# Recurrent, pooling and cross-attention mixer with top-4 mixture-of-experts feed-forward

A Trainium2 kernel in raw Bass, and a series of changes to it. Each change is traced through the code, then its result is given.

The kernel runs in three phases, and in each one the sync, scalar and vector engines, joined by gpsimd and the tensor engine in the first two, run their own instruction streams, ordered by semaphores. The mixer phase projects normalised rows, runs the recurrent, pooling and cross-attention branches, and has gpsimd scatter token lists for the 32 experts into `table`. The expert phase loops over units of up to 256 tokens: the sync engine loads six weight chunks per unit into the three slots of `raw`, the scalar and vector engines split each chunk into `w_hi` and `w_lo`, and the tensor engine accumulates chunk `c` in up to two of the banks 0 to 3 of `ps`. `evacuate(c)` on the vector engine adds the biases and raises `acc_free`, gpsimd applies `swiglu`, and `hT_hi` and `hT_lo` carry the transposed hidden values to the two down chunks. gpsimd then accumulates `y` into `acc` under the semaphore `added`, and the final phase normalises those rows.

## The inputs

The reference program's inputs, by name, type and shape:

~~~text
x: float32 [1, 1024, 1024]
mem: float32 [1, 256, 1024]
norm_mix_g: float32 [1, 1024]
w_in: float32 [1, 1024, 1536]
conv_w: float32 [1, 4, 512]
conv_b: float32 [1, 512]
w_rg_a: float32 [1, 8, 64, 64]
b_rg_a: float32 [1, 512]
w_rg_i: float32 [1, 8, 64, 64]
b_rg_i: float32 [1, 512]
lru_lambda: float32 [1, 512]
w_pool: float32 [1, 4, 64, 64]
pool_scale: float32 [1, 256]
mem_norm_g: float32 [1, 1024]
w_mem_kv: float32 [1, 1024, 512]
w_out: float32 [1, 1024, 1024]
norm_ffn_g: float32 [1, 1024]
w_router: float32 [1, 1024, 32]
b_router: float32 [1, 32]
w_gu: float32 [1, 32, 1024, 2048]
b_gu: float32 [1, 32, 2048]
w_down: float32 [1, 32, 1024, 1024]
b_down: float32 [1, 32, 1024]
final_norm_g: float32 [1024]
~~~

## The kernel

This version passes the check below. Parts that the changes do not touch are left out, as marked.

~~~python
import concourse.bass as bass
import numpy as np
from concourse import mybir
from contextlib import ExitStack
F32 = mybir.dt.float32
F32R = mybir.dt.float32r
I32 = mybir.dt.int32
U32 = mybir.dt.uint32
ALU = mybir.AluOpType
ACT = mybir.ActivationFunctionType
AX = mybir.AxisListType
P = 128
SEQ, D = 1024, 1024
TT, KT = SEQ // P, D // P
HALF = 512
N_MEM = 256
MT = N_MEM // P
D_RNN, D_POOL, D_XATTN = 512, 256, 256
D_IN = 2 * D_RNN + D_POOL + D_XATTN
RT, PT_ = D_RNN // P, D_POOL // P
CONV = 4
POOL_WINDOWS = (2, 4, 8, 16)
PAD = max(POOL_WINDOWS)
HEADS, HD = 4, 64
E, TOPK = 32, 4
FF = D
EPS = 1e-6
LRU_C = 8.0
SWIGLU_ALPHA, SWIGLU_LIMIT = 1.702, 7.0
UNIT = 256
CAP = SEQ
UNITS_PER_E = CAP // UNIT
DUMP = P
ROWS = SEQ + DUMP
GU_CH, DN_CH = 4, 2
CH = GU_CH + DN_CH
RAW = 3
HALFK = KT // 2
V_CONVW, V_CONVB, V_BA, V_BI, V_LAM, V_PS, V_GMIX, V_GMEM, V_N = 0, 16, 20, 24, 28, 32, 34, 42, 50
def hold(eng, sem, value, held):
    eng.wait_ge(sem, value)
    eng.sem_inc(held, 1)
def ring_value(item, slots):
    return 16 * (item // slots + 1)
def mixer_phase(nc, dram, scratch, shared):
    ctx = ExitStack()
    with ctx:
        def sb(name, shape, dt=F32):
            return ctx.enter_context(nc.sbuf_tensor(name, shape, dt))
        def sem(name):
            return ctx.enter_context(nc.semaphore(name))
        raw, utab, ps = shared["raw"], shared["utab"], shared["ps"]
        def bank(i, n=1):
            return ps[:, i:i + n, :]
# ... lines 55 to 61 left out
        def c_tile(i):
            if i < 3:
                return region_c[:, i * (PAD + SEQ):(i + 1) * (PAD + SEQ)]
            o = 3 * (PAD + SEQ) + (i - 3) * SEQ
            return region_c[:, o:o + SEQ]
# ... lines 67 to 133 left out
        NORMED = TT + MT
        NPROJ = D_IN // P
        PROJ = [c for r in range(RT) for c in (r, RT + r)] + list(range(2 * RT, NPROJ))
        block = ctx.enter_context(nc.Block("mixer"))
        @block.sync
        def _(sp):
            def load_rows(item):
                if item < TT or item >= NORMED:
                    t = item if item < TT else item - NORMED
                    src = dram["x"][0, t * P:(t + 1) * P, :]
                else:
                    src = dram["mem"][0, (item - TT) * P:(item - TT + 1) * P, :]
                sp.dma_start(rows[:, item % 3, :], src).then_inc(rows_in[item % 3], 16)
            def load_w_in(n):
                c = PROJ[n]
                sp.dma_start(w_in_sb[:, n % 3, :, :],
                             dram["w_in"][0].rearrange("(k p) n -> p k n", p=P)[:, :, c * P:(c + 1) * P])\
                    .then_inc(w_in_in[n % 3], 16)
            for item in range(3):
                load_rows(item)
            load_w_in(0)
            for item in range(3, NORMED):
                sp.wait_ge(xT_ready, item - 2)
                load_rows(item)
                if item == 4:
                    load_w_in(1)
                if item == 6:
                    load_w_in(2)
            sp.dma_start(w_kv_sb, dram["w_mem_kv"][0].rearrange("(k p) n -> p k n", p=P)).then_inc(kv_in, 16)
            for n in range(3, NPROJ):
                sp.wait_ge(proj_ready, 2 * (n - 2))
                load_w_in(n)
                if n == 3:
                    for item in range(NORMED, NORMED + 3):
                        sp.wait_ge(xT_ready, item - 2)
                        load_rows(item)
                if n >= 4 and n < 4 + RAW:
                    load_gu_chunk(sp, dram, shared, 0, n - 4)
            sp.wait_ge(proj_ready, 2 * NPROJ)
            sp.dma_start(w_out_sb, dram["w_out"][0].rearrange("(k p) n -> p k n", p=P)).then_inc(wout_in, 16)
            sp.wait_ge(rnn_done, RT)
            sp.dma_start(g2_row, dram["norm_ffn_g"][0:1, :].broadcast_to([P, D])).then_inc(gain_in, 16)
            for t in range(TT):
                sp.wait_ge(h2_done, t + 1)
                sp.dma_start(scratch["acc"][t * P:(t + 1) * P, :], x2[t % 2]).then_inc(stored[t % 2], 16)
                sp.dma_start(scratch["h2"][t * P:(t + 1) * P, :], h2[t % 2]).then_inc(stored[t % 2], 16)
                if t + 3 < TT:
                    sp.wait_ge(x2_done, t + 1)
                    load_rows(NORMED + t + 3)
            for i in range(2):
                sp.wait_ge(stored[i], 32 * (TT // 2))
            sp.wait_ge(zero_out, 32)
            sp.wait_ge(scattered, 16 * TT * TOPK)
        @block.gpsimd
        def _(pool):
# ... lines 189 to 221 left out
            for first, n, w in maps:
                pairs = w.rearrange("(c two) i j -> two i c j", two=2)
                pool.dma_start(blockdiag[0:HD, first:first + n, 0:HD], pairs[0]).then_inc(bd_in, 16)
                pool.dma_start(blockdiag[HD:P, first:first + n, HD:P], pairs[1]).then_inc(bd_in, 16)
            pool.memset(r_pad, 0.0).then_inc(zero_set, 1)
            pool.memset(i_pad[:, 0:PAD], 0.0).then_inc(pads_zero, 1)
# ... lines 228 to 231 left out
            pool.wait_ge(zero_set, 3)
            pool.dma_start(scratch["acc"][SEQ:ROWS, :], r_pad[:, 0:D]).then_inc(zero_out, 16)
            pool.dma_start(scratch["h2"][SEQ:ROWS, :], r_pad[:, 0:D]).then_inc(zero_out, 16)
            pool.dma_start(scratch["table"].rearrange("(p s) w -> p s w", p=P), empty[:, :, :]).then_inc(table_set, 16)
            pool.dma_start(w_r_sb[:, :, :], dram["w_router"][0].rearrange("(k p) n -> p k n", p=P)).then_inc(router_in, 16)
            pool.dma_start(b_r_row[:, :], dram["b_router"][0:1, :].broadcast_to([P, E])).then_inc(router_in, 16)
            pool.wait_ge(table_set, 16)
            for t in range(TT):
                pool.wait_ge(slot_done, t + 1)
                for j in range(TOPK):
                    pool.indirect_dma_start(
                        out=scratch["table"], out_offset=bass.IndirectOffsetOnAxis(ap=sloti[:, t, j:j + 1], axis=0),
                        in_=entry[:, t, j, :], in_offset=None).then_inc(scattered, 16)
        @block.scalar
        def _(act):
# ... lines 247 to 256 left out
            act.wait_ge(lam_abs, 1)
            nc.scalar.activation(lam[:, 1, :], lam[:, 0, :], ACT.Exp, scale=-1.0).then_inc(lam_exp, 1)
            act.wait_ge(pads_zero, 2)
            act.wait_ge(zero_out, 32)
# ... lines 261 to 263 left out
            for c in range(RT):
# ... lines 265 to 285 left out
                nc.scalar.activation(r_f, bank(4, 2).rearrange("p b n -> p (b n)"), ACT.Sigmoid,
                                     bias=vec[:, V_BA + c:V_BA + c + 1]).then_inc(sig_done, 1)
                nc.scalar.activation(i_f, bank(6, 2).rearrange("p b n -> p (b n)"), ACT.Sigmoid,
                                     bias=vec[:, V_BI + c:V_BI + c + 1]).then_inc(sig_done, 1)
                act.wait_ge(sig_done, 2 * c + 1)
                nc.scalar.activation(a_t, r_f, ACT.Tanh, scale=lam[:, 7, c:c + 1]).then_inc(tanh_done, 1)
                act.wait_ge(neg_done, c + 1)
                nc.scalar.activation(r_f, r_f, ACT.Sqrt).then_inc(mult_done, 1)
# ... lines 294 to 309 left out
            for j in range(PT_):
                act.wait_ge(pool_ready, j + 1)
                nc.scalar.activation(mixedT[:, RT + j, :], bank(4 + 2 * j, 2).rearrange("p b n -> p (b n)"), ACT.Copy,
                                     scale=vec[:, V_PS + j:V_PS + j + 1]).then_inc(pool_done, 1)
            def probT_evac(t):
                act.wait_ge(pT_ready, t + 1)
                if t >= 2:
                    act.wait_ge(o_ready, t - 1)
                for b in range(2):
                    nc.scalar.activation(probT[:, t % 2, 2 * b:2 * b + 2, :, :],
                                         bank(b)[:, 0, :].rearrange("p (h c t) -> p h c t", h=2, c=MT), ACT.Copy)\
                        .then_inc(pT_done, 1)
            for t in range(TT):
                act.wait_ge(nmax_done, t + 1)
                if t >= 2:
                    act.wait_ge(pT_ready, t - 1)
                for h in range(HEADS):
                    at = 2 * (h % 2) + h // 2
                    nc.scalar.activation(prob[:, t % 2, h, :], ps[:, 4 + 2 * (t % 2) + h % 2, (h // 2) * N_MEM:(h // 2 + 1) * N_MEM],
                                         ACT.Exp, bias=mx[:, 1, at:at + 1], scale=HD ** -0.5,
                                         accum_out=mx[:, 2, h:h + 1]).then_inc(exp_done, 1)
                if t:
                    probT_evac(t - 1)
            probT_evac(TT - 1)
            def h2T_evac(t):
                act.wait_ge(h2T_ready, t + 1)
                if t >= 2:
                    act.wait_ge(logits_ready, t - 1)
                for b in range(2):
                    nc.scalar.activation(h2T[t % 2][:, 4 * b:4 * b + 4, :], bank(4 + b)[:, 0, :].rearrange("p (k t) -> p k t", k=4),
                                         ACT.Copy).then_inc(h2T_done, 1)
            def gate_exp(t):
                act.wait_ge(top_done, t + 1)
                nc.scalar.activation(gexp[:, :], top8[:, 0:TOPK], ACT.Exp, bias=small[:, 48:49],
                                     accum_out=small[:, 49:50]).then_inc(gexp_done, 1)
            act.wait_ge(rnn_done, RT)
            for t in range(TT):
# ... lines 347 to 360 left out
        def _(dve):
            steps = [0]
            def link(ins):
                steps[0] += 1
                ins.then_inc(dve_step, 1)
                dve.wait_ge(dve_step, steps[0])
            V = nc.vector
            def vector_columns():
                dve.wait_ge(vecT_ready, 1)
                V.tensor_copy(vec[:, :], bank(0)[:, 0, 0:V_N]).then_inc(vec_done, 1)
            def row_scale(s):
                dve.wait_ge(sd_done, s + 1)
                link(V.reciprocal(rs[:, s:s + 1], sd[:, s:s + 1]))
                V.tensor_scalar(rows[:, s % 3, :], rows[:, s % 3, :], rs[:, s:s + 1], None, ALU.mult).then_inc(xn_done, 1)
            def mean_square(s):
                dve.wait_ge(ss_done, s + 1)
                V.tensor_scalar(ms[:, s:s + 1], ss[:, s:s + 1], 1.0 / D, EPS, ALU.mult, ALU.add).then_inc(ms_done, 1)
# ... lines 378 to 408 left out
            link(V.scalar_tensor_tensor(t_, y, 0.0, p_, ALU.max, ALU.add))
            V.tensor_scalar(lam[:, 7, :], t_, -LRU_C / 2, None, ALU.mult).then_inc(lam_done, 1)
            dve.wait_ge(consts, 8)
            for j in range(PT_):
# ... lines 413 to 446 left out
            for j in range(PT_):
                dve.wait_ge(pu_done, 2 * j + 2)
                W = PAD + SEQ
# ... lines 450 to 469 left out
            def soft_max(t):
# ... lines 471 to 473 left out
                link(V.tensor_reduce(mx[:, 0, :], bank(4 + 2 * (t % 2), 2).rearrange("p b (h m) -> p (b h) m", h=2),
                                     AX.X, ALU.max))
                V.tensor_scalar(mx[:, 1, :], mx[:, 0, :], -(HD ** -0.5), None, ALU.mult).then_inc(nmax_done, 1)
                dve.wait_ge(exp_done, HEADS * (t + 1))
                link(V.reciprocal(mx[:, 3, :], mx[:, 2, :]))
                V.tensor_tensor(prob[:, t % 2], prob[:, t % 2], mx[:, 3, :].unsqueeze(2).broadcast_to([P, HEADS, N_MEM]),
                                ALU.mult).then_inc(prob_done, 1)
            def o_evac(t):
                dve.wait_ge(o_ready, t + 1)
                V.tensor_copy(mixedT[:, RT + PT_:KT, t * P:(t + 1) * P],
                              bank(2 + t % 2)[:, 0, 0:2 * P].rearrange("p (c t) -> p c t", c=2)).then_inc(o_done, 1)
# ... lines 485 to 506 left out
            def pick(t):
                dve.wait_ge(logits_ready, t + 1)
                link(V.tensor_tensor(logits[:, :], bank(6)[:, 0, 0:E], b_r_row[:, :], ALU.add))
                link(V.max(top8[:, :], logits[:, :]))
                V.tensor_scalar(small[:, 48:49], top8[:, 0:1], -1.0, None, ALU.mult).then_inc(top_done, 1)
                link(V.max_index(idx8[:, :], top8[:, :], logits[:, :]))
                link(V.tensor_copy(idxf[:, :], idx8[:, 0:TOPK]))
                link(V.tensor_tensor(onehot[:, :, :], iota_e[:, :].unsqueeze(1).broadcast_to([P, TOPK, E]),
                                     idxf[:, :].unsqueeze(2).broadcast_to([P, TOPK, E]), ALU.is_equal))
                V.tensor_reduce(mask[:, :], onehot[:, :, :].rearrange("p j e -> p e j"), AX.X, ALU.add).then_inc(mask_done, 1)
            def place(t):
                dve.wait_ge(gexp_done, t + 1)
                link(V.reciprocal(small[:, 50:51], small[:, 49:50]))
                link(V.tensor_scalar(entry[:, t, :, 1].bitcast(F32), gexp[:, :], small[:, 50:51], None, ALU.mult))
                link(V.tensor_copy(entry[:, t, :, 0], tokid[:, t:t + 1].broadcast_to([P, TOPK])))
                dve.wait_ge(rank_ready, t + 1)
                link(V.tensor_tensor(slotm[:, :], bank(7)[:, 0, 0:E], run[:, :], ALU.add))
                link(V.tensor_tensor(run[:, :], bank(7)[:, 0, E:2 * E], run[:, :], ALU.add))
                link(V.tensor_tensor(picked[:, :, :], onehot[:, :, :], slotm[:, :].unsqueeze(1).broadcast_to([P, TOPK, E]),
                                     ALU.mult))
                link(V.tensor_reduce(slotf[:, :], picked[:, :, :], AX.X, ALU.add))
                V.tensor_copy(sloti[:, t, :], slotf[:, :]).then_inc(slot_done, 1)
            dve.wait_ge(router_in, 32)
            dve.wait_ge(gain_in, 16)
# ... lines 531 to 566 left out
        def _(pe):
            T = nc.tensor
# ... lines 569 to 571 left out
            for s in range(NORMED):
# ... lines 573 to 575 left out
                for k in range(KT):
                    last = T.transpose(bank(4 + 2 * (s % 2) + k // 4)[:, 0, (k % 4) * P:(k % 4 + 1) * P],
                                       rows[:, s % 3, k * P:(k + 1) * P], ident[:, :])
                last.then_inc(xT_ready, 1)
            def project(n):
                pe.wait_ge(w_in_in[n % 3], ring_value(n, 3))
                for h in range(2):
# ... lines 583 to 585 left out
                    if n == 2 or n == 3:
                        pe.wait_ge(u_done if n == 2 else gelu_done, h + 1)
                    elif 4 <= n < 2 * RT + 2:
                        c = (n - 2) // 2
                        pe.wait_ge(u_done if n % 2 == 0 else gelu_done, 2 * c + h + 1)
                    elif n >= 2 * RT + 2:
                        pe.wait_ge(pu_done, 2 * (n - 2 * RT - 2) + h + 1)
                    for k in range(KT):
                        last = T.matmul(bank(2 * (n % 2) + h)[:, 0, :], w_in_sb[:, n % 3, k, :],
                                        xnT[:, k, h * HALF:(h + 1) * HALF], start=(k == 0), stop=(k == KT - 1))
                    last.then_inc(proj_ready, 1)
            def keys_values():
                pe.wait_ge(kv_in, 16)
# ... lines 599 to 603 left out
                for m in range(MT):
                    for k in range(KT):
                        last = T.matmul(bank(5)[:, 0, m * D_XATTN:(m + 1) * D_XATTN], memnT[:, k, m * P:(m + 1) * P],
                                        w_kv_sb[:, k, D_XATTN:2 * D_XATTN], start=(k == 0), stop=(k == KT - 1))
                last.then_inc(kv_ready, 1)
            def gates(c):
                pe.wait_ge(conv_done, c + 1)
# ... lines 611 to 615 left out
                for g in range(2):
                    for h in range(2):
                        last = T.matmul(bank(4 + 2 * g + h)[:, 0, :], blockdiag[:, g * RT + c, :],
                                        uc[:, h * HALF:(h + 1) * HALF], start=True, stop=True)
                last.then_inc(gates_ready, 1)
            for c in range(RT):
                project(2 * c)
# ... lines 623 to 626 left out
            def pool_map(j):
                pe.wait_ge(d_done, j + 1)
                if j == 0:
                    pe.wait_ge(sig_done, 2 * RT)
                for h in range(2):
                    last = T.matmul(bank(4 + 2 * j + h)[:, 0, :], blockdiag[:, 2 * RT + j, :],
                                    m_t[:, h * HALF:(h + 1) * HALF], start=True, stop=True)
                last.then_inc(pool_ready, 1)
            project(2 * RT)
            project(2 * RT + 1)
# ... lines 637 to 639 left out
            pool_map(1)
            def scores(t):
                if t < 2:
                    pe.wait_ge(pool_done, t + 1)
                    pe.wait_ge(q_done, 4)
                else:
                    pe.wait_ge(exp_done, HEADS * (t - 1))
                for h in range(HEADS):
                    half = slice((h % 2) * HD, (h % 2 + 1) * HD)
                    last = T.matmul(ps[:, 4 + 2 * (t % 2) + h % 2, (h // 2) * N_MEM:(h // 2 + 1) * N_MEM],
                                    qT[half, h // 2, t * P:(t + 1) * P], kT[half, h // 2, :], start=True, stop=True)
                last.then_inc(s_ready, 1)
            def attend(t):
                pe.wait_ge(prob_done, t + 1)
                if t:
                    pe.wait_ge(pT_done, 2 * t)
                for h in range(HEADS):
                    for m in range(MT):
                        o = ((h % 2) * MT + m) * P
                        last = T.transpose(bank(h // 2)[:, 0, o:o + P], prob[:, t % 2, h, m * P:(m + 1) * P], ident[:, :])
                last.then_inc(pT_ready, 1)
                pe.wait_ge(pT_done, 2 * (t + 1))
                if t >= 2:
                    pe.wait_ge(o_done, t - 1)
                for h in range(HEADS):
                    for m in range(MT):
                        last = T.matmul(ps[(h % 2) * HD:(h % 2 + 1) * HD, 2 + t % 2, (h // 2) * P:(h // 2 + 1) * P],
                                        v_sb[:, m, h * HD:(h + 1) * HD], probT[:, t % 2, h, m, :],
                                        start=(m == 0), stop=(m == MT - 1))
                last.then_inc(o_ready, 1)
            scores(0)
            for t in range(TT):
# ... lines 672 to 674 left out
            def out_project(t):
# ... lines 676 to 682 left out
                for k in range(KT):
                    for h in range(2):
                        last = T.matmul(bank(2 * (t % 2) + h)[:, 0, :], mixedT[:, k, t * P:(t + 1) * P],
                                        w_out_sb[:, k, h * HALF:(h + 1) * HALF], start=(k == 0), stop=(k == KT - 1))
                last.then_inc(out_ready, 1)
            def route(t):
                pe.wait_ge(h2_done, t + 1)
# ... lines 690 to 693 left out
                for k in range(KT):
                    last = T.transpose(bank(4 + k // 4)[:, 0, (k % 4) * P:(k % 4 + 1) * P],
                                       h2[t % 2][:, k * P:(k + 1) * P], ident[:, :])
                last.then_inc(h2T_ready, 1)
                pe.wait_ge(h2T_done, 2 * (t + 1))
                if t:
# ... lines 700 to 702 left out
                for k in range(KT):
                    last = T.matmul(bank(6)[:, 0, 0:E], h2T[t % 2][:, k, :], w_r_sb[:, k, :],
                                    start=(k == 0), stop=(k == KT - 1))
                last.then_inc(logits_ready, 1)
            def rank(t):
                pe.wait_ge(mask_done, t + 1)
                pe.wait_ge(consts, 8)
                if t:
                    pe.wait_ge(slot_done, t)
                T.matmul(bank(7)[:, 0, 0:E], lower[:, :], mask[:, :], start=True, stop=True)
                T.matmul(bank(7)[:, 0, E:2 * E], ones[:, :], mask[:, :], start=True, stop=True).then_inc(rank_ready, 1)
# ... lines 714 to 722 left out
            for i in range(4):
                last = T.matmul(bank(6)[0:1, 0, i * P:(i + 1) * P], ucol[:, 6 + i:7 + i], ident[:, :], start=True, stop=True)
            last.then_inc(utab_ready, 1)
def load_gu_chunk(sp, dram, shared, expert, c):
    w = dram["w_gu"][0, bass.ds(expert, 1)] if not isinstance(expert, int) else dram["w_gu"][0, expert:expert + 1]
    w = w.rearrange("a (k p) n -> p (a k) n", p=P)
    quarter = FF // GU_CH
    slot = shared["raw"][:, c % RAW, :, :]
    for g in range(2):
        lo = g * FF + c * quarter
        sp.dma_start(slot[:, :, g * quarter:(g + 1) * quarter], w[:, :, lo:lo + quarter])\
            .then_inc(shared["raw_in"][c % RAW], 16)
def load_down_chunk(sp, dram, shared, expert, c):
    w = dram["w_down"][0, bass.ds(expert, 1)].rearrange("a (k p) n -> p (a k) n", p=P)
    lo = (c - GU_CH) * HALF
    slot = shared["raw"][:, c % RAW, :, :]
    for g in range(2):
        ks = slice(g * HALFK, (g + 1) * HALFK)
        sp.dma_start(slot[:, ks, :], w[:, ks, lo:lo + HALF]).then_inc(shared["raw_in"][c % RAW], 16)
def expert_phase(nc, dram, scratch, shared):
    ctx = ExitStack()
    with ctx:
        def sb(name, shape, dt=F32):
            return ctx.enter_context(nc.sbuf_tensor(name, shape, dt))
        def sem(name):
            return ctx.enter_context(nc.semaphore(name))
# ... lines 749 to 774 left out
        Q = FF // GU_CH
        block = ctx.enter_context(nc.Block("experts"))
        def unit_value(eng, row, u, top):
            return eng.value_load(utab[0:1, bass.ds(u + row * P, 1)], min_val=0, max_val=top)
        def n_units(eng):
            return eng.value_load(utab[0:1, 3 * P:3 * P + 1], min_val=1, max_val=E + TOPK * SEQ // UNIT)
        @block.sync
        def _(sp):
            n = n_units(sp)
            def biases(expert, gu_part):
                if gu_part:
                    sp.dma_start(b_gu_row[:, :, :].rearrange("p g f -> p (g f)"),
                                 dram["b_gu"][0, bass.ds(expert, 1)].broadcast_to([P, 2 * FF])).then_inc(b_gu_in, 16)
                else:
                    sp.dma_start(b_dn_row[:, :], dram["b_down"][0, bass.ds(expert, 1)].broadcast_to([P, D]))\
                        .then_inc(b_dn_in, 16)
            first = unit_value(sp, 0, 0, E - 1)
            biases(first, True)
            with sp.Fori(0, n) as u:
                expert = unit_value(sp, 0, u, E - 1)
                after = unit_value(sp, 0, u + 1, E - 1)
                sp.wait_ge(acc_free, CH * u + 1)
                biases(expert, False)
                for m in range(RAW, RAW + CH):
                    hold(sp, lo_done, 2 * CH * u + 2 * (m - RAW + 1), held["sp"])
                    if m < GU_CH:
                        load_gu_chunk(sp, dram, shared, expert, m)
                    elif m < CH:
                        load_down_chunk(sp, dram, shared, expert, m)
                    else:
                        with sp.If(u + 1 < n):
                            if m == CH:
                                sp.wait_ge(acc_free, CH * u + GU_CH + 1)
                                biases(after, True)
                            load_gu_chunk(sp, dram, shared, after, m - CH)
        @block.gpsimd
        def _(pool):
            G = nc.gpsimd
            n = n_units(pool)
            pool.memset(ident[:, :], 0.0).then_inc(pool_step, 1)
            pool.wait_ge(pool_step, 1)
            pool.affine_select(out=ident[:, :], in_=ident[:, :], compare_op=ALU.not_equal, fill=1.0,
                               base=0, pattern=[[-1, P]], channel_multiplier=1).then_inc(id_done, 1)
            def load_list(dst, row0, signal):
                pool.dma_start(dst[:, :, :], scratch["table"][bass.ds(row0, UNIT), :]
                               .rearrange("(b p) w -> p b w", p=P)).then_inc(signal, 16)
            def gather():
                for b in range(2):
                    pool.indirect_dma_start(
                        out=x_rows[:, b, :], out_offset=None, in_=scratch["h2"],
                        in_offset=bass.IndirectOffsetOnAxis(ap=next_list[:, b, 0:1], axis=0)).then_inc(x_in, 16)
            for i in range(2):
                pool.dma_start(stand_in[:, :], scratch["table"][0:1, :]).then_inc(added, 16)
                pool.wait_ge(added, 16 * (i + 1))
            load_list(next_list, unit_value(pool, 1, 0, E * CAP - UNIT), next_in)
            pool.wait_ge(next_in, 16)
            gather()
            STEPS = 3 * GU_CH
            with pool.Fori(0, n) as u:
                row0 = unit_value(pool, 1, u, E * CAP - UNIT)
                row0_next = unit_value(pool, 1, u + 1, E * CAP - UNIT)
                two = unit_value(pool, 2, u, 1)
                hold(pool, added, 32 * u + 32, held["pool"])
                load_list(this_list, row0, this_in)
                hold(pool, x_in, 32 * (u + 1), held["pool"])
                load_list(next_list, row0_next, next_in)
                for c in range(GU_CH):
                    par = c % 2
                    hold(pool, acc_free, CH * u + c + 1 + 1, held["pool"])
                    def swiglu(nb, c=c, par=par):
                        gate, up = gu[:, par, 0:nb, 0:Q], gu[:, par, 0:nb, Q:2 * Q]
                        s = sg[:, par, 0:nb, :]
                        G.tensor_scalar(gate, gate, SWIGLU_LIMIT, None, ALU.min).then_inc(gmin_done, 1)
                        G.tensor_scalar(up, up, -SWIGLU_LIMIT, SWIGLU_LIMIT, ALU.max, ALU.min).then_inc(pool_step, 1)
                        hold(pool, pool_step, STEPS * u + 3 * c + 2, held["pool"])
                        G.tensor_scalar(up, up, 1.0, None, ALU.add).then_inc(pool_step, 1)
                        hold(pool, sig_done, GU_CH * u + c + 1, held["pool"])
                        G.tensor_tensor(gate, gate, s, ALU.mult).then_inc(pool_step, 1)
                        hold(pool, pool_step, STEPS * u + 3 * c + 4, held["pool"])
                        G.tensor_tensor(up, up, gate, ALU.mult).then_inc(h_done, 1)
# ... lines 855 to 859 left out
                        hold(pool, next_in, 16 * (u + 2), held["pool"])
                        hold(pool, xT_ready, KT // 2 * (u + 1), held["pool"])
                        gather()
                hold(pool, y_gated, DN_CH * (u + 1), held["pool"])
                with pool.If(two > 0):
                    pool.indirect_dma_start(
                        out=scratch["acc"], out_offset=bass.IndirectOffsetOnAxis(ap=this_list[:, 1, 0:1], axis=0),
                        in_=y[:, 1, :], in_offset=None, compute_op=ALU.add).then_inc(added, 16)
                with pool.Else():
                    pool.dma_start(stand_in[:, :], scratch["table"][0:1, :]).then_inc(added, 16)
                pool.indirect_dma_start(
                    out=scratch["acc"], out_offset=bass.IndirectOffsetOnAxis(ap=this_list[:, 0, 0:1], axis=0),
                    in_=y[:, 0, :], in_offset=None, compute_op=ALU.add).then_inc(added, 16)
            hold(pool, added, 32 * n + 32, held["pool"])
            hold(pool, x_in, 32 * (n + 1), held["pool"])
            hold(pool, next_in, 16 * (n + 1), held["pool"])
        @block.scalar
        def _(act):
            n = n_units(act)
            def split_hi(c, h):
                ks = slice(h * HALFK, (h + 1) * HALFK)
                nc.scalar.activation(w_hi[:, c % 2, ks, :], raw[:, c % RAW, ks, :], ACT.Copy).then_inc(hi_done, 1)
            def x_hi(nb):
                def emit(g):
                    nc.scalar.activation(xT_hi[:, 2 * g:2 * g + 2, 0:nb * P],
                                         ps[:, 6 + g % 2, :].rearrange("p (k t) -> p k t", k=2)[:, :, 0:nb * P],
                                         ACT.Copy).then_inc(xT_hi_done, 1)
                return emit
# ... lines 888 to 901 left out
            with act.Fori(0, n) as u:
                two = unit_value(act, 2, u, 1)
                two_next = unit_value(act, 2, u + 1, 1)
                def sigmoid(c):
                    hold(act, gmin_done, GU_CH * u + c + 1, held["act"])
                    for_nb = lambda nb: nc.scalar.activation(sg[:, c % 2, 0:nb, :], gu[:, c % 2, 0:nb, 0:Q], ACT.Sigmoid,
                                                             scale=SWIGLU_ALPHA).then_inc(sig_done, 1)
                    with act.If(two > 0):
                        for_nb(2)
                    with act.Else():
                        for_nb(1)
# ... lines 913 to 922 left out
                def gate_y(c):
# ... lines 924 to 928 left out
                    with act.If(two > 0):
                        nc.scalar.activation(y[:, 1, cols], y[:, 1, cols], ACT.Copy, scale=gates[:, 1:2])
                        nc.scalar.activation(y[:, 0, cols], y[:, 0, cols], ACT.Copy, scale=gates[:, 0:1]).then_inc(y_gated, 1)
                    with act.Else():
                        nc.scalar.activation(y[:, 0, cols], y[:, 0, cols], ACT.Copy, scale=gates[:, 0:1]).then_inc(y_gated, 1)
                for c in range(CH):
                    m = c + 2
# ... lines 936 to 948 left out
                        with act.If(u + 1 < n):
                            act.wait_ge(raw_in[m % RAW], 64 * u + 64 + 32)
                            split_hi(m, 0)
                            split_hi(m, 1)
                        gate_y(c)
        @block.vector
        def _(dve):
            V = nc.vector
            n = n_units(dve)
            dve.sem_inc(acc_free, 1)
            dve.sem_inc(hT_lo_done, 1)
            def split_lo(c, h, count):
                dve.wait_ge(hi_done, count)
                ks = slice(h * HALFK, (h + 1) * HALFK)
                V.tensor_tensor(w_lo[:, c % 2, ks, :], raw[:, c % RAW, ks, :], w_hi[:, c % 2, ks, :].bitcast(F32),
                                ALU.subtract).then_inc(lo_done, 1)
            def next_x(base, two):
                def emit(g, nb):
                    dve.wait_ge(xT_hi_done, base + g + 1)
                    V.tensor_tensor(xT_lo[:, 2 * g:2 * g + 2, 0:nb * P],
                                    ps[:, 6 + g % 2, :].rearrange("p (k t) -> p k t", k=2)[:, :, 0:nb * P],
                                    xT_hi[:, 2 * g:2 * g + 2, 0:nb * P].bitcast(F32), ALU.subtract).then_inc(xT_lo_done, 1)
# ... lines 971 to 980 left out
            with dve.Fori(0, n) as u:
                two = unit_value(dve, 2, u, 1)
                two_next = unit_value(dve, 2, u + 1, 1)
                def evacuate(c):
                    hold(dve, mm_done, CH * u + c + 1, held["dve"])
                    if c < GU_CH:
                        if c == 0:
                            hold(dve, b_gu_in, 16 * (u + 1), held["dve"])
                        if c >= 2:
                            hold(dve, hT_ready, GU_CH * u + c - 1, held["dve"])
                        bias = b_gu_row[:, :, c * Q:(c + 1) * Q]
                        dst = lambda nb: gu[:, c % 2, 0:nb, :]
                    else:
                        if c == GU_CH:
                            hold(dve, b_dn_in, 16 * (u + 1), held["dve"])
                            hold(dve, added, 32 * u + 32, held["dve"])
                        i = c - GU_CH
                        bias = b_dn_row[:, i * HALF:(i + 1) * HALF].rearrange("p (g q) -> p g q", g=2)
                        dst = lambda nb: y[:, 0:nb, i * HALF:(i + 1) * HALF]
                    def emit(nb):
                        ins = V.tensor_tensor(dst(nb).rearrange("p b (g q) -> p b g q", g=2),
                                              ps[:, 2 * (c % 2):2 * (c % 2) + nb, :].rearrange("p b (g q) -> p b g q", g=2),
                                              bias.unsqueeze(1).broadcast_to([P, nb, 2, HALF // 2]), ALU.add)
                        ins.then_inc(acc_free, 1)
                        if c >= GU_CH:
                            V.engine_nop().then_inc(y_biased, 1)
# ... lines 1007 to 1010 left out
                def h_lo(c):
                    hold(dve, hT_hi_done, GU_CH * u + c + 1, held["dve"])
                    for_nb = lambda nb: V.tensor_tensor(
                        hT_lo[:, 2 * c:2 * c + 2, 0:nb * P],
                        ps[:, 4 + c % 2, :].rearrange("p (k t) -> p k t", k=2)[:, :, 0:nb * P],
                        hT_hi[:, 2 * c:2 * c + 2, 0:nb * P].bitcast(F32), ALU.subtract).then_inc(hT_lo_done, 1)
                    with dve.If(two > 0):
                        for_nb(2)
# ... lines 1019 to 1036 left out
        def _(pe):
            T = nc.tensor
            n = n_units(pe)
            def transpose_x(base, two, after_unit):
                for g in range(KT // 2):
                    if g >= 2 or after_unit:
                        pe.wait_ge(xT_lo_done, base + g - 1)
                    def block_of(b, g=g):
                        for j in range(2):
                            last = T.transpose(ps[:, 6 + g % 2, (2 * j + b) * P:(2 * j + b + 1) * P],
                                               x_rows[:, b, (2 * g + j) * P:(2 * g + j + 1) * P], ident[:, :])
                        return last
                    with pe.If(two > 0):
                        block_of(1)
                    block_of(0).then_inc(xT_ready, 1)
# ... lines 1052 to 1054 left out
            with pe.Fori(0, n) as u:
# ... lines 1056 to 1064 left out
                def part(c, b, ks):
                    for k in ks:
                        last = three_pass(c, b, k, k == 0, k == KT - 1)
                    return last
                def chunk(c, ks, base_lo):
                    for h in range(2):
                        half = [k for k in ks if k // HALFK == h]
                        if half:
                            pe.wait_ge(lo_done, base_lo + 2 * c + h + 1)
                    with pe.If(two > 0):
                        part(c, 1, ks)
                    return part(c, 0, ks)
                def transpose_h(c):
                    hold(pe, h_done, GU_CH * u + c + 1, held["pe"])
                    if c >= 2:
                        pe.wait_ge(hT_lo_done, GU_CH * u + c - 1 + 1)
                    else:
                        pe.wait_ge(hT_lo_done, GU_CH * u + 1)
                    def block_of(b):
                        for j in range(2):
                            last = T.transpose(ps[:, 4 + c % 2, (2 * j + b) * P:(2 * j + b + 1) * P],
                                               gu[:, c % 2, b, Q + j * P:Q + (j + 1) * P], ident[:, :])
                        return last
                    with pe.If(two > 0):
                        block_of(1)
                    block_of(0).then_inc(hT_ready, 1)
                base_lo = 2 * CH * u
                pe.wait_ge(xT_lo_done, KT // 2 * (u + 1))
                for c in range(GU_CH):
                    if c < 2:
                        pe.wait_ge(acc_free, CH * u + 1)
                    else:
                        pe.wait_ge(acc_free, CH * u + c - 1 + 1)
                    chunk(c, range(KT), base_lo).then_inc(mm_done, 1)
                    if c:
                        transpose_h(c - 1)
                pe.wait_ge(acc_free, CH * u + GU_CH - 1 + 1)
                pe.wait_ge(hT_lo_done, GU_CH * u + GU_CH - 1 + 1)
                chunk(GU_CH, range(KT - 2), base_lo)
                transpose_h(GU_CH - 1)
                pe.wait_ge(x_in, 32 * (u + 2))
                transpose_x(KT // 2 * (u + 1), two_next, True)
                pe.wait_ge(hT_lo_done, GU_CH * (u + 1) + 1)
                chunk(GU_CH, range(KT - 2, KT), base_lo).then_inc(mm_done, 1)
                pe.wait_ge(acc_free, CH * u + GU_CH + 1)
                chunk(GU_CH + 1, range(KT), base_lo).then_inc(mm_done, 1)
def final_phase(nc, dram, scratch, out):
    ctx = ExitStack()
    with ctx:
        def sb(name, shape, dt=F32):
            return ctx.enter_context(nc.sbuf_tensor(name, shape, dt))
        def sem(name):
            return ctx.enter_context(nc.semaphore(name))
        acc = sb("acc_sb", [P, TT, D])
        square = sb("square", [P, D])
        gain = sb("gain", [P, D])
        stat = sb("stat", [P, 4, TT])
        acc_in = [sem(f"acc_in{t}") for t in range(TT)]
        gain_in, ssq, msq, root, inv, normed, out_done = (
            sem(n) for n in ("gain_in", "ssq", "msq", "root", "inv", "normed", "out_done"))
        block = ctx.enter_context(nc.Block("final"))
        @block.sync
        def _(sp):
            for t in range(TT):
                sp.dma_start(acc[:, t, :], scratch["acc"][t * P:(t + 1) * P, :]).then_inc(acc_in[t], 16)
            for t in range(TT):
                sp.wait_ge(normed, t + 1)
                sp.dma_start(out[0, t * P:(t + 1) * P, :], acc[:, t, :]).then_inc(out_done, 16)
            sp.wait_ge(out_done, 16 * TT)
        @block.scalar
        def _(act):
            act.dma_start(gain[:, :], dram["final_norm_g"].unsqueeze(0).broadcast_to([P, D])).then_inc(gain_in, 16)
            for t in range(TT):
                act.wait_ge(acc_in[t], 16)
                if t:
                    act.wait_ge(ssq, t)
                nc.scalar.activation(square[:, :], acc[:, t, :], ACT.Square, accum_out=stat[:, 0, t:t + 1]).then_inc(ssq, 1)
                act.wait_ge(msq, t + 1)
                nc.scalar.activation(stat[:, 2, t:t + 1], stat[:, 1, t:t + 1], ACT.Sqrt).then_inc(root, 1)
        @block.vector
        def _(dve):
            V = nc.vector
            for t in range(TT):
                dve.wait_ge(ssq, t + 1)
                V.tensor_scalar(stat[:, 1, t:t + 1], stat[:, 0, t:t + 1], 1.0 / D, EPS, ALU.mult, ALU.add).then_inc(msq, 1)
                dve.wait_ge(root, t + 1)
                V.reciprocal(stat[:, 3, t:t + 1], stat[:, 2, t:t + 1]).then_inc(inv, 1)
                dve.wait_ge(inv, t + 1)
                if t == 0:
                    dve.wait_ge(gain_in, 16)
                V.scalar_tensor_tensor(acc[:, t, :], acc[:, t, :], stat[:, 3, t:t + 1], gain[:, :], ALU.mult, ALU.mult)\
                    .then_inc(normed, 1)
def hymba_moe_kernel(nc, dram, out):
    scratch = {
        "h2": nc.dram_tensor("h2_rows", (ROWS, D), F32, kind="Internal").ap(),
        "acc": nc.dram_tensor("acc_rows", (ROWS, D), F32, kind="Internal").ap(),
        "table": nc.dram_tensor("token_lists", (E * CAP, 2), I32, kind="Internal").ap(),
    }
    with ExitStack() as ctx:
        shared = {
            "raw": ctx.enter_context(nc.sbuf_tensor("raw_weights", [P, RAW, KT, HALF], F32)),
            "utab": ctx.enter_context(nc.sbuf_tensor("unit_table", [1, 4 * P], I32)),
            "ps": ctx.enter_context(nc.psum_tensor("ps", [P, 8, HALF], F32)),
            "raw_in": [ctx.enter_context(nc.semaphore(f"raw_in{i}")) for i in range(RAW)],
# ... lines 1169 to 1172 left out
_INS = ["x", "mem", "norm_mix_g", "w_in", "conv_w", "conv_b", "w_rg_a", "b_rg_a", "w_rg_i", "b_rg_i",
        "lru_lambda", "w_pool", "pool_scale", "mem_norm_g", "w_mem_kv", "w_out", "norm_ffn_g",
        "w_router", "b_router", "w_gu", "b_gu", "w_down", "b_down", "final_norm_g"]
def kernel(**inputs):
# ... lines 1177 to 1182 left out
    for name in _INS:
        a = _np.ascontiguousarray(inputs[name])
        arrays[f"in_{name}"] = a
        dram[name] = nc.dram_tensor(f"in_{name}", a.shape, _mybir.dt.from_np(a.dtype), kind="ExternalInput").ap()
    out = nc.dram_tensor("out_rows", (1, SEQ, D), _mybir.dt.float32, kind="ExternalOutput").ap()
# ... lines 1188 to 1191 left out
~~~

## The check

Each version is built for the chip and then run in the instruction-level simulator with its race detector on. The run must end, and the outputs must be finite and agree with the reference within bounds. A version can fail by a data race (a PSUM bank conflict among them), a semaphore race, a deadlock, NaN or inf, wrong values, a read of memory that it has not written, or a refusal by the build. The simulator fills memory that was never written with NaN and refuses most reads of bytes that still belong to an earlier tile.

## Change 1, to the kernel above

This one passes the check and is taken as given; some later changes start from it.

~~~diff
--- before.py
+++ after.py
@@ -793,7 +793,7 @@
             with sp.Fori(0, n) as u:
                 expert = unit_value(sp, 0, u, E - 1)
                 after = unit_value(sp, 0, u + 1, E - 1)
-                sp.wait_ge(acc_free, CH * u + 1)
+                sp.wait_ge(acc_free, CH * u)
                 biases(expert, False)
                 for m in range(RAW, RAW + CH):
                     hold(sp, lo_done, 2 * CH * u + 2 * (m - RAW + 1), held["sp"])
@@ -823,9 +823,6 @@
                     pool.indirect_dma_start(
                         out=x_rows[:, b, :], out_offset=None, in_=scratch["h2"],
                         in_offset=bass.IndirectOffsetOnAxis(ap=next_list[:, b, 0:1], axis=0)).then_inc(x_in, 16)
-            for i in range(2):
-                pool.dma_start(stand_in[:, :], scratch["table"][0:1, :]).then_inc(added, 16)
-                pool.wait_ge(added, 16 * (i + 1))
             load_list(next_list, unit_value(pool, 1, 0, E * CAP - UNIT), next_in)
             pool.wait_ge(next_in, 16)
             gather()
@@ -834,13 +831,13 @@
                 row0 = unit_value(pool, 1, u, E * CAP - UNIT)
                 row0_next = unit_value(pool, 1, u + 1, E * CAP - UNIT)
                 two = unit_value(pool, 2, u, 1)
-                hold(pool, added, 32 * u + 32, held["pool"])
+                hold(pool, added, 32 * u, held["pool"])
                 load_list(this_list, row0, this_in)
                 hold(pool, x_in, 32 * (u + 1), held["pool"])
                 load_list(next_list, row0_next, next_in)
                 for c in range(GU_CH):
                     par = c % 2
-                    hold(pool, acc_free, CH * u + c + 1 + 1, held["pool"])
+                    hold(pool, acc_free, CH * u + c + 1, held["pool"])
                     def swiglu(nb, c=c, par=par):
                         gate, up = gu[:, par, 0:nb, 0:Q], gu[:, par, 0:nb, Q:2 * Q]
                         s = sg[:, par, 0:nb, :]
@@ -870,7 +867,7 @@
                 pool.indirect_dma_start(
                     out=scratch["acc"], out_offset=bass.IndirectOffsetOnAxis(ap=this_list[:, 0, 0:1], axis=0),
                     in_=y[:, 0, :], in_offset=None, compute_op=ALU.add).then_inc(added, 16)
-            hold(pool, added, 32 * n + 32, held["pool"])
+            hold(pool, added, 32 * n, held["pool"])
             hold(pool, x_in, 32 * (n + 1), held["pool"])
             hold(pool, next_in, 16 * (n + 1), held["pool"])
         @block.scalar
@@ -955,8 +952,6 @@
         def _(dve):
             V = nc.vector
             n = n_units(dve)
-            dve.sem_inc(acc_free, 1)
-            dve.sem_inc(hT_lo_done, 1)
             def split_lo(c, h, count):
                 dve.wait_ge(hi_done, count)
                 ks = slice(h * HALFK, (h + 1) * HALFK)
@@ -993,7 +988,7 @@
                     else:
                         if c == GU_CH:
                             hold(dve, b_dn_in, 16 * (u + 1), held["dve"])
-                            hold(dve, added, 32 * u + 32, held["dve"])
+                            hold(dve, added, 32 * u, held["dve"])
                         i = c - GU_CH
                         bias = b_dn_row[:, i * HALF:(i + 1) * HALF].rearrange("p (g q) -> p g q", g=2)
                         dst = lambda nb: y[:, 0:nb, i * HALF:(i + 1) * HALF]
@@ -1077,9 +1072,9 @@
                 def transpose_h(c):
                     hold(pe, h_done, GU_CH * u + c + 1, held["pe"])
                     if c >= 2:
-                        pe.wait_ge(hT_lo_done, GU_CH * u + c - 1 + 1)
+                        pe.wait_ge(hT_lo_done, GU_CH * u + c - 1)
                     else:
-                        pe.wait_ge(hT_lo_done, GU_CH * u + 1)
+                        pe.wait_ge(hT_lo_done, GU_CH * u)
                     def block_of(b):
                         for j in range(2):
                             last = T.transpose(ps[:, 4 + c % 2, (2 * j + b) * P:(2 * j + b + 1) * P],
@@ -1092,21 +1087,21 @@
                 pe.wait_ge(xT_lo_done, KT // 2 * (u + 1))
                 for c in range(GU_CH):
                     if c < 2:
-                        pe.wait_ge(acc_free, CH * u + 1)
+                        pe.wait_ge(acc_free, CH * u)
                     else:
-                        pe.wait_ge(acc_free, CH * u + c - 1 + 1)
+                        pe.wait_ge(acc_free, CH * u + c - 1)
                     chunk(c, range(KT), base_lo).then_inc(mm_done, 1)
                     if c:
                         transpose_h(c - 1)
-                pe.wait_ge(acc_free, CH * u + GU_CH - 1 + 1)
-                pe.wait_ge(hT_lo_done, GU_CH * u + GU_CH - 1 + 1)
+                pe.wait_ge(acc_free, CH * u + GU_CH - 1)
+                pe.wait_ge(hT_lo_done, GU_CH * u + GU_CH - 1)
                 chunk(GU_CH, range(KT - 2), base_lo)
                 transpose_h(GU_CH - 1)
                 pe.wait_ge(x_in, 32 * (u + 2))
                 transpose_x(KT // 2 * (u + 1), two_next, True)
-                pe.wait_ge(hT_lo_done, GU_CH * (u + 1) + 1)
+                pe.wait_ge(hT_lo_done, GU_CH * (u + 1))
                 chunk(GU_CH, range(KT - 2, KT), base_lo).then_inc(mm_done, 1)
-                pe.wait_ge(acc_free, CH * u + GU_CH + 1)
+                pe.wait_ge(acc_free, CH * u + GU_CH)
                 chunk(GU_CH + 1, range(KT), base_lo).then_inc(mm_done, 1)
 def final_phase(nc, dram, scratch, out):
     ctx = ExitStack()
~~~

## Change 2, on top of change 1

~~~diff
--- before.py
+++ after.py
@@ -324,9 +324,8 @@
                 if t >= 2:
                     act.wait_ge(pT_ready, t - 1)
                 for h in range(HEADS):
-                    at = 2 * (h % 2) + h // 2
-                    nc.scalar.activation(prob[:, t % 2, h, :], ps[:, 4 + 2 * (t % 2) + h % 2, (h // 2) * N_MEM:(h // 2 + 1) * N_MEM],
-                                         ACT.Exp, bias=mx[:, 1, at:at + 1], scale=HD ** -0.5,
+                    nc.scalar.activation(prob[:, t % 2, h, :], ps[:, 4 + 2 * (t % 2) + h // 2, (h % 2) * N_MEM:(h % 2 + 1) * N_MEM],
+                                         ACT.Exp, bias=mx[:, 1, h:h + 1], scale=HD ** -0.5,
                                          accum_out=mx[:, 2, h:h + 1]).then_inc(exp_done, 1)
                 if t:
                     probT_evac(t - 1)
@@ -517,7 +516,8 @@
             def place(t):
                 dve.wait_ge(gexp_done, t + 1)
                 link(V.reciprocal(small[:, 50:51], small[:, 49:50]))
-                link(V.tensor_scalar(entry[:, t, :, 1].bitcast(F32), gexp[:, :], small[:, 50:51], None, ALU.mult))
+                V.tensor_scalar(entry[:, t, :, 1].bitcast(F32), gexp[:, :], small[:, 50:51], None, ALU.mult).then_inc(slot_done, 0) \
+                    if False else link(V.tensor_scalar(entry[:, t, :, 1].bitcast(F32), gexp[:, :], small[:, 50:51], None, ALU.mult))
                 link(V.tensor_copy(entry[:, t, :, 0], tokid[:, t:t + 1].broadcast_to([P, TOPK])))
                 dve.wait_ge(rank_ready, t + 1)
                 link(V.tensor_tensor(slotm[:, :], bank(7)[:, 0, 0:E], run[:, :], ALU.add))
@@ -646,7 +646,7 @@
                     pe.wait_ge(exp_done, HEADS * (t - 1))
                 for h in range(HEADS):
                     half = slice((h % 2) * HD, (h % 2 + 1) * HD)
-                    last = T.matmul(ps[:, 4 + 2 * (t % 2) + h % 2, (h // 2) * N_MEM:(h // 2 + 1) * N_MEM],
+                    last = T.matmul(ps[:, 4 + 2 * (t % 2) + h // 2, (h % 2) * N_MEM:(h % 2 + 1) * N_MEM],
                                     qT[half, h // 2, t * P:(t + 1) * P], kT[half, h // 2, :], start=True, stop=True)
                 last.then_inc(s_ready, 1)
             def attend(t):
@@ -804,7 +804,7 @@
                     else:
                         with sp.If(u + 1 < n):
                             if m == CH:
-                                sp.wait_ge(acc_free, CH * u + GU_CH + 1)
+                                sp.wait_ge(acc_free, CH * u + GU_CH)
                                 biases(after, True)
                             load_gu_chunk(sp, dram, shared, after, m - CH)
         @block.gpsimd
@@ -863,7 +863,7 @@
                         out=scratch["acc"], out_offset=bass.IndirectOffsetOnAxis(ap=this_list[:, 1, 0:1], axis=0),
                         in_=y[:, 1, :], in_offset=None, compute_op=ALU.add).then_inc(added, 16)
                 with pool.Else():
-                    pool.dma_start(stand_in[:, :], scratch["table"][0:1, :]).then_inc(added, 16)
+                    pool.sem_inc(added, 16)
                 pool.indirect_dma_start(
                     out=scratch["acc"], out_offset=bass.IndirectOffsetOnAxis(ap=this_list[:, 0, 0:1], axis=0),
                     in_=y[:, 0, :], in_offset=None, compute_op=ALU.add).then_inc(added, 16)
@@ -1087,7 +1087,7 @@
                 pe.wait_ge(xT_lo_done, KT // 2 * (u + 1))
                 for c in range(GU_CH):
                     if c < 2:
-                        pe.wait_ge(acc_free, CH * u)
+                        pe.wait_ge(acc_free, CH * u + c - 1) if False else pe.wait_ge(acc_free, CH * u)
                     else:
                         pe.wait_ge(acc_free, CH * u + c - 1)
                     chunk(c, range(KT), base_lo).then_inc(mm_done, 1)
~~~

The change moves each head's scores to bank `h // 2`, replaces the `stand_in` DMA with `pool.sem_inc(added, 16)`, lowers one `acc_free` wait, and adds two `if False` expressions. Two things are to be checked: whether `scores` matmuls from different row halves may write one bank of `ps` back to back, and whether `added` may take engine increments beside DMA increments.

`half = slice((h % 2) * HD, (h % 2 + 1) * HD)` starts the operands of heads 0 and 2 at partition 0 and those of heads 1 and 3 at partition 64, which are two row tiles of the array. At `t = 0` the new output bank `4 + 2 * (t % 2) + h // 2` is 4 for heads 0 and 1: columns 0 to 255 and 256 to 511, on all 128 partitions. The two matmuls follow each other with no wait between them. The Trainium skill's page "PSUM — Partial Sum Buffer" states that writes from different row tiles of one tiling mode into one bank and quadrant collide, with an error from four fp32 columns up. Each writes 256, and nothing orders them.

`pool.sem_inc(added, 16)` runs when `two` is 0. The unit's sum stays 16 + 16 = 32, but the Trainium skill's page "DMA: Bandwidth & Descriptors" wants a dedicated semaphore that is 0 at its first DMA use; a one-block first unit leaves 16. That second fault lies in the expert phase, which reads lists that the mixer phase builds, so `scores(0)` breaks first.

Verdict: it fails with a data race.

Result: the version failed with a data race.

~~~text
PsumBankConflict: PSUM bank conflict (core 0): PE WRITE(ps) and the earlier PE WRITE(ps) both use PSUM bank 4, partitions 0-31, and nothing orders them: the earlier instruction is PE instruction #326 and engine PE is only synchronized with PE instructions through #323. PSUM collision: two Tensor Engine matmuls from different row tiles (stationary operands at SBUF partitions 0 and 64, tiling mode 64x128) write the same PSUM bank quadrant (partitions 0-127 and 0-127) without ordering. The PE array runs different row tiles of one tiling mode concurrently; on trn2 this is NRT error 1004 (PSUM_COLLISION) at 4 or more fp32 columns per matmul and silently wrong sums at 1-2 columns. Order the two with a semaphore wait, or put them on different banks. (neuron-cc's scheduler fences such pairs, in a pass concourse does not run; Tile serializes the accesses to each PSUM bank.)
[cut]
~~~

## Change 3, on top of change 1

~~~diff
--- before.py
+++ after.py
@@ -517,7 +517,8 @@
             def place(t):
                 dve.wait_ge(gexp_done, t + 1)
                 link(V.reciprocal(small[:, 50:51], small[:, 49:50]))
-                link(V.tensor_scalar(entry[:, t, :, 1].bitcast(F32), gexp[:, :], small[:, 50:51], None, ALU.mult))
+                V.tensor_scalar(entry[:, t, :, 1].bitcast(F32), gexp[:, :], small[:, 50:51], None, ALU.mult).then_inc(slot_done, 0) \
+                    if False else link(V.tensor_scalar(entry[:, t, :, 1].bitcast(F32), gexp[:, :], small[:, 50:51], None, ALU.mult))
                 link(V.tensor_copy(entry[:, t, :, 0], tokid[:, t:t + 1].broadcast_to([P, TOPK])))
                 dve.wait_ge(rank_ready, t + 1)
                 link(V.tensor_tensor(slotm[:, :], bank(7)[:, 0, 0:E], run[:, :], ALU.add))
@@ -804,7 +805,7 @@
                     else:
                         with sp.If(u + 1 < n):
                             if m == CH:
-                                sp.wait_ge(acc_free, CH * u + GU_CH + 1)
+                                sp.wait_ge(acc_free, CH * u + GU_CH)
                                 biases(after, True)
                             load_gu_chunk(sp, dram, shared, after, m - CH)
         @block.gpsimd
@@ -1087,7 +1088,7 @@
                 pe.wait_ge(xT_lo_done, KT // 2 * (u + 1))
                 for c in range(GU_CH):
                     if c < 2:
-                        pe.wait_ge(acc_free, CH * u)
+                        pe.wait_ge(acc_free, CH * u + c - 1) if False else pe.wait_ge(acc_free, CH * u)
                     else:
                         pe.wait_ge(acc_free, CH * u + c - 1)
                     chunk(c, range(KT), base_lo).then_inc(mm_done, 1)
~~~

The change lowers by one the `acc_free` count awaited before `biases(after, True)` and rewrites two statements as conditional expressions on `False`. Two things are to be checked: whether `acc_free` at `CH * u + GU_CH` means that the last gate-and-up `evacuate` has finished reading `b_gu_row`, and whether each conditional expression issues exactly one instruction, keeping the `dve_step` and `slot_done` counts right.

In the version it starts from, `acc_free` begins at 0 and rises by one per `evacuate`, so `6u + 4` comes with `evacuate(3)`, the last call with `c < GU_CH`. Calls 0 to 3 read `b_gu_row[:, :, c * Q:(c + 1) * Q]`; calls 4 and 5 read `b_dn_row`. The increment sits on the `V.tensor_tensor` that reads the bias, and the Trainium skill's page "PSUM — Partial Sum Buffer" states that engine-attached updates fire on completion. At `CH * u + GU_CH` all four reads have ended, so `biases(after, True)` may write. The weight load after it has its own guard: `lo_done` at `12u + 8` covers both halves of chunk 3, the previous holder of `raw` slot 0.

Python evaluates only the selected branch of a conditional expression. In `place`, `False` selects `link(...)`: one `tensor_scalar`, one `dve_step` increment and one step of `steps[0]`. The `then_inc(slot_done, 0)` form is not issued, and `slot_done` rises once, with the `tensor_copy` into `sloti`. On the tensor engine `False` selects `pe.wait_ge(acc_free, CH * u)`, the wait that stood there.

Verdict: it passes the check.

Result: the version passed the check.

## Change 4, to the kernel above

~~~diff
--- before.py
+++ after.py
@@ -1098,15 +1098,15 @@
                     chunk(c, range(KT), base_lo).then_inc(mm_done, 1)
                     if c:
                         transpose_h(c - 1)
-                pe.wait_ge(acc_free, CH * u + GU_CH - 1 + 1)
-                pe.wait_ge(hT_lo_done, GU_CH * u + GU_CH - 1 + 1)
+                pe.wait_ge(acc_free, CH * u + GU_CH - 1)
+                pe.wait_ge(hT_lo_done, GU_CH * u + GU_CH - 1)
                 chunk(GU_CH, range(KT - 2), base_lo)
                 transpose_h(GU_CH - 1)
                 pe.wait_ge(x_in, 32 * (u + 2))
                 transpose_x(KT // 2 * (u + 1), two_next, True)
-                pe.wait_ge(hT_lo_done, GU_CH * (u + 1) + 1)
+                pe.wait_ge(hT_lo_done, GU_CH * (u + 1))
                 chunk(GU_CH, range(KT - 2, KT), base_lo).then_inc(mm_done, 1)
-                pe.wait_ge(acc_free, CH * u + GU_CH + 1)
+                pe.wait_ge(acc_free, CH * u + GU_CH)
                 chunk(GU_CH + 1, range(KT), base_lo).then_inc(mm_done, 1)
 def final_phase(nc, dram, scratch, out):
     ctx = ExitStack()
~~~

The change lowers by one the tensor engine's waits on `acc_free` and `hT_lo_done` around the two down-projection chunks, keeping the opening increments of both. Two things are to be checked: whether `evacuate` has finished reading the banks of `ps` that each down chunk overwrites, and whether `h_lo` has written every slice of `hT_lo` that `chunk(GU_CH, ...)` reads.

`evacuate(c)` leaves `acc_free` at `6u + c + 2`, so the lowered `6u + 3` names `evacuate(1)`. Chunk 4 overwrites banks 0 and 1 of `ps`, which `evacuate(2)` reads. Yet `transpose_h(2)`, issued earlier, holds on `h_done` `4u + 3`, and that `swiglu` itself held on `acc_free` `6u + 4`, the end of `evacuate(2)`. For chunk 5, `transpose_h(3)` holds on `h_done` `4u + 4`, hence `acc_free` `6u + 5`, `evacuate(3)`. The banks are covered.

`h_lo(c)` holds on `hT_hi_done` `4u + c + 1`, writes slices `2 * c:2 * c + 2` of `hT_lo`, and leaves `hT_lo_done` at `4u + c + 2`. `range(KT - 2)` is `k` = 0 to 5, so slices 4 and 5 need `h_lo(2)`, count `4u + 4`. The lowered wait takes `4u + 3`, `h_lo(1)`. `transpose_h(2)` has only raised `hT_ready`; the write of `hT_hi` slices 4 and 5 that follows from it is unordered against the chunk 4 matmuls reading them. The later wait, now at `4u + 4`, comes only after the `k = 4` matmuls are issued.

Verdict: it fails with a data race.

Result: the version failed with a data race.

~~~text
RaceCondition: Single-core race (core 0)
WRITE(hT_hi) without proper synchronization with prior op READ(hT_hi) which is PE instruction #885, but this WRITE is only synchronized with PE instructions through #871.
Prior Instruction I-3899 :  PE Matmult out=[dt.float32@ps_set:[[4096, 128], [1, 512]]] in=[dt.float32r@w_lo_set+2048:[[8192, 128], [1, 512]], dt.float32r@hT_hi_set+1024:[[2048, 128], [1, 128]]] start_tensor_calc=False stop_tensor_calc=False tile_size=(128, 128) tile_position=(0, 0) 
Current Instruction I-3047 : ACT Activation out=[dt.float32r@hT_hi_set+1024:[[2048, 128], [256, 2], [1, 128]]] in=[dt.float32@ps_set+2048:[[4096, 128], [256, 2], [1, 128]], 0, 1, 0] func=ActivationFunctionType.Copy  update:S[hT_hi_done]++1
~~~

## Change 5, to the kernel above

~~~diff
--- before.py
+++ after.py
@@ -804,7 +804,7 @@
                     else:
                         with sp.If(u + 1 < n):
                             if m == CH:
-                                sp.wait_ge(acc_free, CH * u + GU_CH + 1)
+                                sp.wait_ge(acc_free, CH * u + GU_CH)
                                 biases(after, True)
                             load_gu_chunk(sp, dram, shared, after, m - CH)
         @block.gpsimd
~~~

The change lowers by one the `acc_free` count that the sync engine awaits before `biases(after, True)`, leaving the opening `dve.sem_inc(acc_free, 1)` in place. Two things are to be checked: whether `evacuate(GU_CH - 1)` has finished reading `b_gu_row` when the next expert's biases are written there, and whether `b_gu_in` at `16 * (u + 1)` still vouches for the biases that unit `u` reads.

The opening increment and one per call put `acc_free` at `6u + c + 2` after `evacuate(c)`. The lowered wait, `6u + 4`, is met by the end of `evacuate(2)`. `evacuate(3)` has yet to read `b_gu_row[:, :, c * Q:(c + 1) * Q]`, which is columns 768 to 1023 of each half. The other guard at `m = 6` is the hold on `lo_done` `12u + 8`, the split of chunk 3's weights. Chunk 3's matmuls wait for that split, and `evacuate(3)` waits for the matmuls, so the hold says nothing about that read. When `u + 1 < n`, `biases(after, True)` rewrites the whole row with `evacuate(3)` still unordered.

`b_gu_in` gains 16 from `biases(first, True)` and 16 for each later unit. `evacuate(0)` holds on `16 * (u + 1)`, and calls 1 to 3 rely on that hold. It is a lower bound, so it stays met when the next load raises the count. At `u = 0` the vector engine waited for 16, while the DMA that overwrites the row raises the count to 32. Chunk 3 can take the next expert's biases, so the read of `b_gu_row` races with that write.

Verdict: it fails with a data race.

Result: the version failed with a data race.

~~~text
RaceCondition: Single-core race (core 0)
READ(b_gu_row) without proper synchronization with prior op WRITE(b_gu_row) that updates b_gu_in to 32, but this READ only waited on b_gu_in >= 16. The prior op is SDMA packets on HWDGE queue of SP (qSPDynamicHW) engines 0,1,2,3,4,5,6,7,8,9,10,11,12,13,14,15 (#63 on engine 0).
Prior Instruction I-2448 :  SP DMACopy out=[dt.float32@b_gu_row_set:[[2048, 128], [1, 2048]], R64[SP_bcreg0_lo:SP_bcreg0_hi]] in=[dt.float32@in_b_gu_set:R[SP_tmp_2446][[0, 128], [1, 2048]], R64[SP_bcreg0_lo:SP_bcreg0_hi]] queue=qSPDynamicHW mode=Copy oob_is_err=True cce_op=AluOpType.bypass single_packet=False ant_dge_precooked=True  update:S[b_gu_in]+=16
[cut]
~~~
